# A change to a kernel

A Trainium2 kernel in Tile for eight cores. Each change is traced through the code before it is run; then its result is given, and at the end why.

## The inputs

From the reference program:

~~~python
D_MODEL = 1024
BATCH = 1
SEQ = 1024
DEPTH = 1
D_ATTN = D_MODEL // 2
HEAD_DIM_A = 64
N_HEADS_A = D_ATTN // HEAD_DIM_A
DILATED_BRANCHES = ((128, 1), (512, 4), (2048, 16))
BAND_BLOCK = 128
D_MLSTM = D_MODEL // 2
N_HEADS_M = 4
HEAD_DIM_M = D_MLSTM // N_HEADS_M
CONV_WIDTH = 4
MLSTM_CHUNK = 128
D_MIX = D_ATTN + D_MLSTM
PROJ_WIDTHS = (D_ATTN, D_ATTN, D_ATTN, D_MLSTM, D_MLSTM, D_MLSTM, N_HEADS_M, N_HEADS_M)
N_EXPERTS = 32
TOP_K = 4
D_EXPERT = D_MODEL
SWIGLU_LIMIT = 7.0
SWIGLU_ALPHA = 1.702
MOE_BLOCK = 128
DEEPNORM_ALPHA = (2 * DEPTH) ** 0.25
DEEPNORM_BETA = (8 * DEPTH) ** -0.25
LN_EPS = 1e-5
RMS_EPS = 1e-6
kernel_name = "hymba_dilated_mlstm_moe_deepnorm"
~~~

The reference program's inputs, by name, type and shape, before any split over the cores:

~~~text
x: bfloat16 [1, 1024, 1024]
w_in: bfloat16 [1, 1024, 3080]
conv_w: bfloat16 [1, 4, 512]
conv_b: bfloat16 [1, 512]
w_mq: bfloat16 [1, 4, 128, 128]
w_mk: bfloat16 [1, 4, 128, 128]
b_igate: bfloat16 [1, 4]
b_fgate: bfloat16 [1, 4]
mnorm_g: bfloat16 [1, 512]
w_out: bfloat16 [1, 1024, 1024]
ln1_g: bfloat16 [1, 1024]
ln1_b: bfloat16 [1, 1024]
w_router: bfloat16 [1, 1024, 32]
b_router: bfloat16 [1, 32]
w_gate: bfloat16 [1, 32, 1024, 1024]
b_gate: bfloat16 [1, 32, 1024]
w_up: bfloat16 [1, 32, 1024, 1024]
b_up: bfloat16 [1, 32, 1024]
w_down: bfloat16 [1, 32, 1024, 1024]
b_down: bfloat16 [1, 32, 1024]
ln2_g: bfloat16 [1, 1024]
ln2_b: bfloat16 [1, 1024]
~~~

## The kernel

This version passes the check below. Parts that the changes do not touch are left out, as marked.

~~~python
import numpy as np
import concourse.bass as bass
from concourse import mybir
from concourse.replica_groups import PhysicalAddress, get_dma_mask_from_physical, logical_to_physical_core_id
BF = mybir.dt.bfloat16
F32 = mybir.dt.float32
U32 = mybir.dt.uint32
I32 = mybir.dt.int32
CAP = 256
SYNC = mybir.DependencyInfo(mybir.DependencyClass.Sync, mybir.DependencyReason.SCHED_ONLY)
ALU = mybir.AluOpType
ACT = mybir.ActivationFunctionType
# ... lines 13 to 37 left out
def _consts():
# ... lines 39 to 54 left out
    perm2 = [(f == 4 * (p % 32) + r) for r in range(4)]
    perm3 = [(f == 8 * (p % 16) + b) for b in range(8)]
    own2 = (np.arange(4)[None, :] == p // 32)
    own3 = (np.arange(8)[None, :] == p // 16)
# ... lines 59 to 67 left out
def kernel(tc, ins, outs):
# ... lines 69 to 78 left out
    pid = nc.partition_id()
    hd = pid // 2
# ... lines 81 to 83 left out
    with tc.sbuf_pool(name="wpool", bufs=4) as wpool, tc.sbuf_pool(name="keep", bufs=1) as keep, tc.sbuf_pool(name="b16", bufs=2) as b16p:
        psc = tc.psum_pool(name="ps", bufs=6)
        psp = psc.__enter__()
        poc = tc.psum_pool(name="po", bufs=2)
        pop = poc.__enter__()
        def ps(dt=F32, shape=None):
            return psp.tile(shape or [128, 512], dt, name="ps", tag="ps")
# ... lines 91 to 94 left out
        idb = idt[:]
# ... lines 96 to 105 left out
        own2 = cb[:, 1568:1572]
        own3 = cb[:, 1572:1580]
        perm2 = cb[:, 1580:2092].rearrange("p (r f) -> p r f", r=4)
        perm3 = cb[:, 2092:3116].rearrange("p (r f) -> p r f", r=8)
        idf = cf[:, 0:128]
        tri_f = cf[:, 128:256]
        ones_f = cf[:, 256:384]
# ... lines 113 to 121 left out
        brt = keep.tile([128, 32], BF, name="brt")
        cols = keep.tile([128, 128], F32, name="cols")
# ... lines 124 to 131 left out
        mx_ = mix.__enter__()
        b2c = tc.sbuf_pool(name="b2", bufs=16)
        b2p = b2c.__enter__()
        f4c = tc.sbuf_pool(name="f4", bufs=2)
        f4p = f4c.__enter__()
        ptp = tc.sbuf_pool(name="ptp", bufs=3)
        ptpool = ptp.__enter__()
        s2c = tc.sbuf_pool(name="s2", bufs=4)
        s2p = s2c.__enter__()
        def b2t(shape, name):
            return b2p.tile(shape, BF, name=name, tag="b2")
# ... lines 143 to 145 left out
        zt = b2t([128, 1024], "zt")
        nc.vector.memset(zt[:], 0.0)
        spin = ps()
        def keep_busy(n, src):
            for i in range(n):
                nc.tensor.matmul(spin[:], src[:, 0:128], src[:, 0:512], start=True, stop=True, skip_group_check=True)
# ... lines 152 to 156 left out
        xT = b16p.tile([128, 8, 1024], BF, name="xT", tag="b16")
        ws = mx_.tile([128, 8, 392], BF, name="ws")
        def wcol(c0, n, o):
            src = w_in[0, :, bass.ds(c0, n)].rearrange("(k p) c -> p k c", p=128)
            nc.sync.dma_start(out=ws[:, :, o:o + n], in_=src, allow_slow_non_contiguous=True)
# ... lines 162 to 165 left out
        wcol(pid * 64, 64, 0)
        wcol(pid * 64 + 512, 64, 64)
        for t in range(4, 8):
            xload(t)
        wcol(hd * 128 + 1536, 128, 256)
        nc.sync.dma_start(out=ws[:, :, 384:392], in_=w_in[0, :, 3072:3080].rearrange("(k p) c -> p k c", p=128), allow_slow_non_contiguous=True)
        for o, nm, k in ((0, "b_gate", 32), (32, "b_up", 32), (64, "b_down", 32), (96, "mnorm_g", 4), (100, "ln1_g", 8), (108, "ln1_b", 8),
                         (116, "conv_w", 4), (120, "conv_b", 1)):
            src = ins[nm][0]
            if len(src.shape) == 2:
                src = src.rearrange("a b -> (a b)")
            nc.scalar.dma_start(out=rows[o:o + k, :], in_=src.rearrange("(k p) -> k p", p=128))
        big = mx_.tile([128, 2], BF, name="big")
        nc.scalar.dma_start(out=big[:, 0:1], in_=ins["b_igate"][0].partition_broadcast(128), allow_slow_non_contiguous=True)
        nc.scalar.dma_start(out=big[:, 1:2], in_=ins["b_fgate"][0].partition_broadcast(128), allow_slow_non_contiguous=True)
        nc.sync.dma_start(out=cb[:, 0:NM], in_=cbf_d[:, 0:NM])
        nc.sync.dma_start(out=cf[:], in_=cf_d[:, :])
        wcol(pid * 64 + 1024, 64, 128)
        wcol(pid * 64 + 2048, 64, 192)
# ... lines 185 to 190 left out
        wr = mx_.tile([128, 8, 32], BF, name="wr")
        nc.sync.dma_start(out=wr[:], in_=ins["w_router"][0].rearrange("(k p) c -> p k c", p=128))
        nc.sync.dma_start(out=brt[:], in_=ins["b_router"][0].partition_broadcast(128))
        nc.sync.dma_start(out=xo[:], in_=x[0, bass.ds(pid * 128, 128), :])
        def xpose(t):
            p = ps(BF, [128, 8, 128])
            for d in range(8):
                nc.tensor.transpose(p[:, d, :], xs[:, t, 128 * d:128 * d + 128], idb)
            (nc.vector.tensor_copy if t % 2 else nc.scalar.copy)(xT[:, :, 128 * t:128 * t + 128], p[:])
        def proj(o, n, h):
            p = ps()
            for d in range(8):
                nc.tensor.matmul(p[0:n, :], ws[:, d, o:o + n], xT[:, d, 512 * h:512 * h + 512], start=d == 0, stop=d == 7)
            return p
        xm = b2t([128, 1028], "xm")
# ... lines 206 to 210 left out
        pcol = ps(BF, [128, 128])
        nc.tensor.transpose(pcol[:], rows[:], idb)
        nc.vector.tensor_copy(cols[:], pcol[:])
        bge = cols[:, 0:32].rearrange("p (e k) -> p e k", e=4)
        bue = cols[:, 32:64].rearrange("p (e k) -> p e k", e=4)
        bde = cols[:, 64:96].rearrange("p (e k) -> p e k", e=4)
        g1c = cols[:, 100:108]
        b1c = cols[:, 108:116]
        qT = b2t([65, 1024], "qT")
        kT = b2t([65, 1024], "kT")
        nc.gpsimd.memset(kT[64:65, :], -1.0)
        nc.gpsimd.memset(qT[64:65, :], 0.0)
        def qkproj(h):
            p = proj(0, 128, h)
            nc.scalar.copy(qT[0:64, 512 * h:512 * h + 512], p[0:64, :])
            nc.vector.tensor_copy(kT[0:64, 512 * h:512 * h + 512], p[64:128, :])
        mxs = mx_.tile([128, 24], BF, name="mxs")
        def s4(tl, r, b0, n):
            return tl[:, bass.ds(r + 512 * b0, n, step=4)]
        def s8(tl, b):
            return tl[:, bass.ds(b, 128, step=8)]
        def score(o, q, k, mask, first):
            nc.tensor.matmul(o, idb, mask, start=first, stop=False, skip_group_check=True)
            nc.tensor.matmul(o, q, k, start=False, stop=True, skip_group_check=True)
        def p1_local(g):
            p = ps(F32, [128, 2, 256])
            for i in range(2):
                b = 2 * g + i
                qb = qT[:, 128 * b:128 * b + 128]
                if b == 0:
                    score(p[:, i, 128:256], qb, kT[:, 0:128], m_cur, True)
                else:
                    score(p[:, i, :], qb, kT[:, 128 * b - 128:128 * b + 128], m_prev_cur, i == 0)
            if g == 0:
                nc.vector.reduce_max(mxs[:, 0:1], p[:, 0, 128:256], axis=AX.X)
                nc.vector.reduce_max(mxs[:, 1:2], p[:, 1, :], axis=AX.X)
            else:
                nc.vector.reduce_max(mxs[:, 2 * g:2 * g + 2], p[:], axis=AX.X)
        def p1_four():
            p = ps(F32, [128, 4, 128])
            for r in range(4):
                score(p[:, r, :], s4(qT, r, 0, 128), s4(kT, r, 0, 128), m_cur, r == 0)
            nc.vector.reduce_max(mxs[:, 8:12], p[:], axis=AX.X)
        def p1_four2(g):
            p = ps(F32, [128, 2, 256])
            for i in range(2):
                r = 2 * g + i
                score(p[:, i, :], s4(qT, r, 1, 128), s4(kT, r, 0, 256), m_prev_cur, i == 0)
            nc.vector.reduce_max(mxs[:, 12 + 2 * g:14 + 2 * g], p[:], axis=AX.X)
        def p1_eight(g):
            p = ps(F32, [128, 4, 128])
            for i in range(4):
                b = 4 * g + i
                score(p[:, i, :], s8(qT, b), s8(kT, b), m_blk, i == 0)
            nc.vector.reduce_max(mxs[:, 16 + 4 * g:20 + 4 * g], p[:], axis=AX.X)
# ... lines 266 to 270 left out
        for w in range(4):
            nc.vector.tensor_scalar(dg[:, w, :], idb, cols[:, 116 + w:117 + w], None, ALU.mult)
        wo = b16p.tile([128, 8, 1024], BF, name="wo", tag="b16")
        nc.sync.dma_start(out=wo[0:64], in_=ins["w_out"][0, 0:512, :].rearrange("(s p) c -> p s c", p=64))
        nc.sync.dma_start(out=wo[64:128], in_=ins["w_out"][0, 512:1024, :].rearrange("(s p) c -> p s c", p=64))
        for tl, nm in ((g1, "ln1_g"), (b1, "ln1_b"), (g2, "ln2_g"), (b2, "ln2_b")):
            nc.sync.dma_start(out=tl[:], in_=ins[nm][0].partition_broadcast(128))
        wts = {}
        def load_w(i, pool, halves=(0, 1)):
            e, nm = i // 3, ("w_gate", "w_up", "w_down")[i % 3]
            if (e, nm) not in wts:
                wts[e, nm] = pool.tile([128, 8, 1024], BF, name="wt", tag="b16" if pool is b16p else "wt")
            return [nc.sync.dma_start(out=wts[e, nm][:, 4 * hf:4 * hf + 4, :],
                                      in_=ins[nm][0, e, 512 * hf:512 * hf + 512, :].rearrange("(k p) c -> p k c", p=128)) for hf in halves]
        for i in range(4):
# ... lines 286 to 321 stand in the diff
        xcT = b2t([128, 1024], "xcT")
        cneg = cols[:, 121:122]
        nc.vector.tensor_scalar(cneg, cols[:, 120:121], -1.0, None, ALU.mult)
        def conv(h):
            hs = slice(512 * h, 512 * h + 512)
            pc = ps()
            for w in range(4):
                nc.tensor.matmul(pc[:], dg[:, w, :], xm[:, 1 + w + 512 * h:1 + w + 512 * h + 512], start=w == 0, stop=w == 3)
            sg = s2p.tile([128, 512], F32, name="sg", tag="s2")
            nc.scalar.activation(sg[:], pc[:], ACT.Exp, scale=-1.0, bias=cneg)
            nc.scalar.activation(sg[:], sg[:], ACT.Ln, bias=1.0)
            nc.scalar.activation(sg[:], sg[:], ACT.Exp, scale=-1.0)
            nc.vector.scalar_tensor_tensor(xcT[:, hs], pc[:], cols[:, 120:121], sg[:], ALU.add, ALU.mult)
        vT = b2t([128, 1024], "vT")
        def vproj(h):
            p = proj(128, 128, h)
            nc.scalar.copy(vT[:, 512 * h:512 * h + 512], p[:])
        va = mx_.tile([128, 3, 8, 128], BF, name="va")
# ... lines 340 to 358 stand in the diff
        wcol_ = mx_.tile([128, 8], F32, name="wcol_")
# ... lines 360 to 372 stand in the diff
            nc.vector.tensor_tensor_scan(Bb[:, 4 * h:4 * h + 4, :].rearrange("p c t -> p (c t)"), pbb[:].rearrange("p c t -> p (c t)"),
# ... lines 374 to 380 stand in the diff
            for h in range(2):
                Xh = s2p.tile([128, 4, 128], F32, name="X", tag="s2")
                Rh = s2p.tile([128, 4, 128], F32, name="R", tag="s2")
                for c in range(4):
                    nc.vector.scalar_tensor_tensor(Xh[:, c, :], mTf, bj[:, 4 * h + c:4 * h + c + 1], Bb[:, 4 * h + c, :], ALU.add, ALU.subtract)
                c0 = 1 if h == 0 else 0
                nc.gpsimd.tensor_tensor(Rh[:, c0:4, :], Bend[:, 4 * h + c0 - 1:4 * h + 3].unsqueeze(2).to_broadcast([128, 4 - c0, 128]), Bb[:, 4 * h + c0:4 * h + 4, :], ALU.subtract)
                Xs.append(Xh)
# ... lines 389 to 421 stand in the diff
            (nc.scalar.copy if h else nc.vector.tensor_copy)(qT[64:65, 512 * h:512 * h + 512], p[0:1, :])
        po = [pop.tile([128, 512], F32, name=f"po{h}", tag="po") for h in range(2)]
        opened = [True, True]
        def pv(h, o, vt, pt):
            nc.tensor.matmul(o, vt, pt, start=opened[h], stop=False, skip_group_check=True)
            opened[h] = False
        units = []
        for b in range(8):
            n = 256 if b < 7 else 128
            units.append((kT[:, 128 * b:128 * b + 128], qT[:, 128 * b:128 * b + n], mT_cur_next[:, 0:n], va[:, 0, b, :],
                          [(128 * b + 128 * i, 1) for i in range(n // 128)], n))
        for b in range(8):
            units.append((s8(kT, b), s8(qT, b), mT_blk, va[:, 2, b, :], b, 128))
        for r in range(4):
            for b in range(2):
                n = 256 if b == 0 else 128
                units.append((s4(kT, r, b, 128), s4(qT, r, b, n), mT_cur_next[:, 0:n], va[:, 1, 2 * r + b, :],
                              [(r + 512 * (b + i), 4) for i in range(n // 128)], n))
        groups = []
        cur, tot = [], 0
        for u in units:
            if tot + u[5] > 512:
                groups.append((cur, tot))
                cur, tot = [], 0
# ... lines 446 to 457 stand in the diff
                        pv(h, po[h][:, bass.ds(outsl, 64, step=8)], vt, pt[:, off + 64 * h:off + 64 * h + 64])
                else:
                    for i, (s0, stp) in enumerate(outsl):
                        pv(s0 // 512, po[s0 // 512][:, bass.ds(s0 % 512, 128, step=stp)], vt, pt[:, off + 128 * i:off + 128 * i + 128])
        qm = b2t([128, 1024], "qm")
        km = b2t([128, 1024], "km")
        kt = b2t([128, 8, 128], "kt")
        def qkm(h):
            hs = slice(512 * h, 512 * h + 512)
            p = ps()
            nc.tensor.matmul(p[:], wmqk[:, 0, :], xcT[:, hs], start=True, stop=True)
            nc.scalar.mul(qm[:, hs], p[:], 128.0 ** -0.5)
            p = ps()
            nc.tensor.matmul(p[:], wmqk[:, 1, :], xcT[:, hs], start=True, stop=True)
            nc.vector.tensor_copy(km[:, hs], p[:])
            p = ps(F32, [128, 4, 128])
# ... lines 474 to 482 stand in the diff
                    nc.tensor.matmul(pm[:, g, :], wom[:, d, 128 * g:128 * g + 128], xTo[:, d, :], start=d == 0, stop=d == 7)
            tho = s2p.tile([128, 4, 128], F32, name="tho", tag="s2")
# ... lines 485 to 521 stand in the diff
            for c in range(4 * h, min(7, 4 * h + 4)):
                if c == 0:
# ... lines 524 to 551 stand in the diff
                nc.tensor.matmul(p[:, c % 4, :], vm[:, c, :], PT[:, c, :], start=c % 4 == 0, stop=c == 0, skip_group_check=True)
                if c:
                    nc.tensor.matmul(p[:, c % 4, :], Cb[:, c, :], qs[:, c, :], start=False, stop=True, skip_group_check=True)
            pv_ = p[:].rearrange("p c t -> p (c t)")
            dn = s2p.tile([64, 512], F32, name="dn", tag="s2")
            nc.scalar.activation(dn[:], pv_[64:128], ACT.Abs)
            nc.scalar.activation(dn[:], dn[:], ACT.Ln, bias=eps30[:])
# ... lines 559 to 570 stand in the diff
            nc.tensor.matmul(warm[:], idb, snd[:, 0:512], start=True, stop=True, skip_group_check=True)
        rcv = b2t([128, 8, 128], "rcv")
        with tc.collective(replica_groups=GROUPS, shared_outs=[rcv[:]], sems=1) as cc:
            inc = cc.remote_dma_broadcast_einops(rcv[:], snd[:].rearrange("p (s t) -> p s t", s=8), remote_sem=cc.sems[0],
                                                 rearrange="R p S t -> S p R t")
            cc.wait_inc(cc.sems[0], inc, acquire=[rcv[:]])
        epsr = mx_.tile([128, 1], F32, name="epsr")
        nc.vector.memset(epsr[:], 1e-6)
        sq = b2t([128, 8, 128], "sq")
        sqi = nc.vector.tensor_tensor(sq[64:128], rcv[64:128], rcv[64:128], ALU.mult)
        hz = nc.sync.dma_start(out=hall[1024:1280, :].rearrange("(t p) c -> p t c", p=128), in_=zt[:].unsqueeze(1).to_broadcast([128, 2, 1024]))
        zeros = [nc.sync.dma_start(out=ypart[hh][0:1024, :].rearrange("(t p) c -> p t c", p=128), in_=zt[:, 0:512].unsqueeze(1).to_broadcast([128, 8, 512]))
                 for hh in range(2)]
        for dma in [hz] + zeros:
            tc.add_manual_dep(dma.ins, sqi.ins.name, SYNC, reason="the exchange of the features goes first")
        pss = ps(F32, [128, 4, 128])
        for h in range(4):
            for i in range(2):
                nc.tensor.matmul(pss[:, h, :], ones_o[64:128, :], sq[64:128, 2 * h + i, :], start=(h == 0 and i == 0), stop=i == 1, skip_group_check=True)
        for i in range(5):
            nc.tensor.matmul(warm[:], idb, rcv[:, 0:4, :], start=True, stop=True, skip_group_check=True)
        rs = b2t([128, 4, 128], "rs")
        rsl = s2p.tile([128, 4, 128], F32, name="rsl", tag="s2")
        nc.scalar.activation(rsl[64:128], pss[64:128], ACT.Ln, bias=epsr[64:128])
        nc.scalar.activation(rs[64:128], rsl[64:128], ACT.Exp, scale=-0.5)
# ... lines 596 to 602 stand in the diff
        hT = f4t([128, 8, 128], "hT")
        z = f4t([128, 1024], "z")
        for h in range(2):
            hs = slice(512 * h, 512 * h + 512)
            py = ps()
            for s in range(8):
                nc.tensor.matmul(py[:], rc2[:, s, :], wo[:, s, hs], start=s == 0, stop=s == 7)
            nc.vector.scalar_tensor_tensor(z[:, hs], xo[:, hs], ALPHA, py[:], ALU.mult, ALU.add)
            nc.vector.bn_stats(st1[:, h, :], z[:, hs])
            pt_ = ps(F32, [128, 4, 128])
            for d in range(4):
                nc.tensor.transpose(pt_[:, d, :], z[:, 512 * h + 128 * d:512 * h + 128 * d + 128], idf)
            nc.scalar.copy(hT[:, 4 * h:4 * h + 4], pt_[:])
        load_w(4, b16p, (0,))
        pl = ps(F32, [128, 32])
        for d in range(8):
            nc.tensor.matmul(pl[:], hT[:, d, :], gwr[:, d, :], start=d == 0, stop=d == 7)
# ... lines 620 to 622 left out
        nc.scalar.activation(rstd1[:], mv1[:, 1:2], ACT.Ln, bias=epsl[:])
        nc.scalar.activation(rstd1[:], rstd1[:], ACT.Exp, scale=-0.5)
# ... lines 625 to 627 left out
        nc.vector.scalar_tensor_tensor(zg1[:], z[:], mv1[:, 0:1], g1[:], ALU.subtract, ALU.mult)
        lg = mx_.tile([128, 32], F32, name="lg")
        nc.vector.scalar_tensor_tensor(lg[:], cg[:], nmu[:], pl[:], ALU.mult, ALU.add)
        nc.vector.scalar_tensor_tensor(lg[:], lg[:], rstd1[:], cbr[:], ALU.mult, ALU.add)
        for h in range(2):
            hs = slice(512 * h, 512 * h + 512)
            nc.vector.scalar_tensor_tensor(hb[:, hs], zg1[:, hs], rstd1[:], b1[:, hs], ALU.mult, ALU.add)
# ... lines 635 to 639 left out
        last_exp = nc.scalar.activation(ex[:], lg[:], ACT.Exp, bias=nm[:])
# ... lines 641 to 646 left out
        with tc.issue_after(last_g.ins):
            nc.vector.scalar_tensor_tensor(hres[:], zg1[:], rstd1[:], b1[:], ALU.mult, ALU.add)
# ... lines 649 to 651 left out
        s2c.__exit__(None, None, None)
        ptp.__exit__(None, None, None)
        f4c.__exit__(None, None, None)
        b2c.__exit__(None, None, None)
        mix.__exit__(None, None, None)
        poc.__exit__(None, None, None)
        psc.__exit__(None, None, None)
        with tc.sbuf_pool(name="w2", bufs=1) as w2, tc.sbuf_pool(name="moe", bufs=1) as mo, tc.sbuf_pool(name="moe2", bufs=2) as mo2, \
                tc.sbuf_pool(name="sp", bufs=3) as sp, \
                tc.psum_pool(name="psg", bufs=2) as psg, tc.psum_pool(name="psd", bufs=4) as psd, tc.psum_pool(name="pst", bufs=2) as pst:
            NE = (mybir.EngineType.PE, mybir.EngineType.DVE, mybir.EngineType.Activation)
            bias3 = mo.tile([128, 96], F32, name="bias3")
            nc.scalar.copy(bias3[:], cols[:, 0:96])
            nc.scalar.activation(bias3[:, 32:64], cols[:, 32:64], ACT.Identity, bias=1.0)
# ... lines 666 to 683 left out
            def slots(S, pidx, e, h, k0):
                for r in range(8):
                    nc.tensor.matmul(pidx, S[:, r, 128 * h:128 * h + 128], V[:, r, e, :], start=(r == 0 and h == 0), stop=r == 7,
                                     skip_group_check=True)
            def index(sx, ixo, gto, ac, n=2):
                nc.vector.tensor_tensor(ac, sx[:, 0:n, 4], slot_neg[:, 0:n], ALU.mult)
                nc.vector.tensor_tensor(ac, ac, sx[:, 0:n, 0], ALU.add)
                nc.vector.tensor_tensor(sx[:, 0:n, 4], sx[:, 0:n, 1], slot_hi[:, 0:n], ALU.add)
                nc.vector.tensor_tensor(ixo, ac, sx[:, 0:n, 4], ALU.add)
                nc.vector.tensor_tensor(gto, sx[:, 0:n, 2], sx[:, 0:n, 3], ALU.add)
            with tc.collective(replica_groups=GROUPS, shared_outs=[gall[:], hall[0:1024, :]], sems=3) as cc:
                i0 = cc.remote_dma_broadcast_einops(hall[0:1024, 0:256], hb[:, 0:256], remote_sem=cc.sems[2], repeat="R p c -> S (R p) c")
                i1 = cc.remote_dma_broadcast_einops(gall[:], gts[:], remote_sem=cc.sems[0], repeat="R p c -> S p R c")
                i2 = cc.remote_dma_broadcast_einops(hall[0:1024, 256:1024], hb[:, 256:1024], remote_sem=cc.sems[1], repeat="R p c -> S (R p) c")
# ... lines 698 to 700 left out
            nc.vector.tensor_copy(G4[:], gall[:, :, bass.ds(pid * 4, 4)])
# ... lines 702 to 704 left out
            pp = pst.tile([128, 8, 4], F32, name="pp", tag="pst")
            nc.tensor.matmul(pp[:], tri_s, M4[:], start=True, stop=False, skip_group_check=True)
            for r in range(7):
                nc.tensor.matmul(pp[:, r + 1:8, :], ones_b, M4[:, r:r + 1, :].to_broadcast([128, 7 - r, 4]), start=False, stop=r == 6, skip_group_check=True)
# ... lines 709 to 711 left out
            nc.vector.scalar_tensor_tensor(pos[:], pp[:], 1.0, M4[:], ALU.add, ALU.mult)
            nc.vector.tensor_copy(V[:, :, :, 2], G4[:])
            nc.vector.tensor_tensor(V[:, :, :, 3], G4[:], V[:, :, :, 2], ALU.subtract)
            nc.vector.tensor_scalar(cnt[:, 0:4], pcn[:], 1.0, float(CAP), ALU.max, ALU.min)
            nc.vector.reduce_max(cnt[:, 4:5], pcn[:], axis=AX.X)
            def onehot(e, S, r0, r1):
                for r in range(r0, r1):
                    nc.vector.tensor_scalar(S[:, r, :], iota_c, pos[:, r, e:e + 1], None, ALU.is_equal)
            def find(e, S, sx):
                pidx = psd.tile([128, 2, 5], F32, name="pidx", tag="psd")
                for h in range(2):
                    slots(S, pidx[:, h, :], e, h, 0)
# ... lines 724 to 727 left out
            def new_S():
                return sp.tile([128, 8, CAP], BF, name="S"), mo2.tile([128, 2, 5], F32, name="sx")
            def gather(k):
                return nc.gpsimd.indirect_dma_start(out=xg[k][:], out_offset=None, in_=hall[:, :],
                                                    in_offset=bass.IndirectOffsetOnAxis(ap=ix[:, k:k + 1], axis=0))
            def dyn(ap, rr, eng):
                return ap.shape_from_register(rr[eng]) if rr else ap
            def tr(xs_, both=True):
                xgT = mo2.tile([128, 8, CAP], BF, name="xgT")
                evict = []
                for h, xh in enumerate(xs_):
                    p = pst.tile([128, 8, 128], BF, name="pt", tag="pst")
                    for d in range(8):
                        nc.tensor.transpose(p[:, d, :], xh[:, 128 * d:128 * d + 128], idb)
                    evict.append((xgT[:, :, 128 * h:128 * h + 128], p))
                def finish():
                    for o, p in evict:
                        if both:
                            nc.vector.tensor_copy(o[:, 0:4], p[:, 0:4])
                            nc.scalar.copy(o[:, 4:8], p[:, 4:8])
# ... lines 748 to 750 left out
            def gu(W3, bias, t, xgT, W, rr, pre=(), post=()):
                p = psg.tile([128, 2, CAP], F32, name="pg", tag="psg")
                for j in range(2):
                    for d in range(8):
                        nc.tensor.matmul(dyn(p[:, j, 0:W], rr, "PE"), W3(j, t)[:, d], dyn(xgT[:, d, 0:W], rr, "PE"),
                                         start=(j == 0 and d == 0), stop=d == 7, skip_group_check=True)
# ... lines 757 to 759 left out
                nc.vector.tensor_scalar(dyn(g, rr, "DVE"), dyn(p[:, 0, 0:W], rr, "DVE"), bias(0, t), 7.0, ALU.add, ALU.min)
                nc.scalar.activation(dyn(u, rr, "ACT"), dyn(p[:, 1, 0:W], rr, "ACT"), ACT.Identity, bias=bias(1, t))
# ... lines 762 to 764 left out
            def pair(t0, t1, W):
                g, u, s = gw[:, t0:t1, 0:W], uw[:, t0:t1, 0:W], sw[:, t0:t1, 0:W]
# ... lines 767 to 769 left out
            def gate_up(W3, bias, xgT, W, rr, mid=lambda t: None, last=lambda: None):
# ... lines 771 to 773 left out
                for t in range(8):
                    gu(W3, bias, t, xgT, W, rr, pre.get(t, ()), post.get(t, ()))
# ... lines 776 to 779 left out
            def dn(W3, bias, dts, W, rr):
                pd = {}
                def mm(dt, ts):
                    if dt not in pd:
                        pd[dt] = psd.tile([128, 512], F32, name="pd", tag="psd")
                    for t in ts:
                        nc.tensor.matmul(dyn(pd[dt][:, 0:W], rr, "PE"), W3(2, dt)[:, t], dyn(sw[:, t, 0:W], rr, "PE"),
                                         start=t == 0, stop=t == 7)
                def out_(dt):
                    nc.scalar.activation(dyn(yw[:, dt, 0:W], rr, "ACT"), dyn(pd[dt][:, 0:W], rr, "ACT"), ACT.Identity, bias=bias(2, dt))
# ... lines 790 to 797 left out
            def fin(e, c, blocks):
                prev = dve = mul = None
                for h, gcol, icol, ye in blocks:
                    p = pst.tile([128, 4, 128], BF, name="pf", tag="pst")
                    for d in range(4):
                        nc.tensor.transpose(p[:, d, :], yw[:, 4 * c + d, 128 * h:128 * h + 128], idb)
# ... lines 804 to 808 left out
                    sc = nc.gpsimd.indirect_dma_start(out=ypart[c][:, :], out_offset=bass.IndirectOffsetOnAxis(ap=icol, axis=0),
# ... lines 810 to 816 left out
            S0 = sp.tile([128, 8, CAP], BF, name="S")
# ... lines 818 to 826 left out
            with tc.If(nmax > CAP):
                with tc.For_i(0, 24, 1) as k:
                    left = nc.values_load(rem[:].rearrange("o a b -> o (a b)")[:, bass.ds(k, 1)], min_val=-1024, max_val=1024,
                                          skip_runtime_bounds_check_because="a count of the 1024 tokens less a multiple of 128 up to 896")
                    with tc.If(left > 0):
# ... lines 832 to 842 left out
                        S = sp.tile([128, 8, CAP], BF, name="S")
# ... lines 844 to 860 left out
                            p = psg.tile([128, 2, CAP], F32, name="pg", tag="psg")
# ... lines 862 to 881 left out
            def early():
# ... lines 883 to 885 left out
                S, sx = new_S()
# ... lines 887 to 903 left out
            engs = {"PE": nc.tensor, "DVE": nc.vector, "ACT": nc.scalar}
# ... lines 905 to 950 left out
            with tc.collective(replica_groups=GROUPS, shared_outs=[rsum[0][:], rsum[1][:]], shared_ins=[ypart[0][:, :], ypart[1][:, :]], sems=2) as cc:
                incs = []
                for c in range(2):
# ... lines 954 to 958 left out
                    incs.append(cc.remote_dma_broadcast_einops(rsum[c][:], ypart[c][0:1024, :], remote_sem=cc.sems[c],
# ... lines 960 to 1002 left out
            with tc.collective(replica_groups=GROUPS, shared_outs=[oall_[:]], sems=4) as cc:
                for arm in tc.SwitchCoreId([mybir.EngineType.Pool], n=128):
# ... lines 1005 to 1007 left out
                    for c in range(2 if rank else 0):
                        cs = slice(512 * c, 512 * c + 512)
                        cc.remote_dma(oall_[:, rank, cs], ob[:, cs], remote_sem=cc.sems[2 * (rank // 4) + c], pid=pa.pnc, routing_id=pa.rid, dma_engine_mask=mask)
                    if rank == 0:
                        for k in range(4):
                            n = 0
                            for r in range(max(1, 4 * (k // 2)), 4 * (k // 2) + 4):
                                src = logical_to_physical_core_id(arm.logical + r, arm.node_id_4)
# ... lines 1016 to 1020 left out
~~~

## The check

Each version is built for the chip and then run in the instruction-level simulator with its race detector on. The run must end, and the outputs must be finite and agree with the reference within bounds. A version can fail by a data race, a semaphore race, a deadlock, NaN or inf, wrong values, a read of memory that it has not written, or a refusal by the build. The simulator fills memory that was never written with NaN and refuses most reads of bytes that still belong to an earlier tile. Tile gives a tile its slot at its first write; tiles of one tag take their slots in the order in which the code first writes them, while other ready work may be reordered; a deadlock over slots is found when the kernel is built.

## Change 1, to the kernel above

~~~diff
--- before.py
+++ after.py
@@ -286,36 +286,46 @@
             load_w(i, wpool)
         zer = mx_.tile([128, 1], F32, name="zer")
         nc.gpsimd.memset(zer[:], 0.0)
-        def gates():
+        gs = mx_.tile([128, 5, 8], F32, name="gs")
+        gi, lf, gf, t1, lfp = (gs[:, i, :] for i in range(5))
+        bigf = mx_.tile([128, 2], F32, name="bigf")
+        GB = mx_.tile([128, 16], F32, name="GB")
+        bj, G = GB[:, 0:8], GB[:, 8:16]
+        spl = b2t([128, 1024], "spl")
+        T3, T3T, sel = spl[:, 0:48], spl[0:48, 128:256], spl[0:48, 256:272]
+        nc.vector.tensor_copy(bigf[:], big[:])
+        nc.vector.tensor_tensor(sel, idb[0:48, 0:16], idb[0:48, 16:32], ALU.add)
+        nc.vector.tensor_tensor(sel, sel, idb[0:48, 32:48], ALU.add)
+        def gates_pe():
             pg = ps(F32, [128, 8, 8])
             for t in range(8):
                 for d in range(8):
                     nc.tensor.matmul(pg[:, t, :], xT[:, d, 128 * t:128 * t + 128], ws[:, d, 384:392], start=d == 0, stop=d == 7)
-            gi = mx_.tile([128, 8], F32, name="gi")
-            gf = mx_.tile([128, 8], F32, name="gf")
-            bigf = mx_.tile([128, 2], F32, name="bigf")
-            nc.vector.tensor_copy(bigf[:], big[:])
-            nc.vector.tensor_scalar(gi[:], pg[:, :, bass.ds(hd, 1)].squeeze(2), bigf[:, 0:1], None, ALU.add)
-            nc.vector.tensor_scalar(gf[:], pg[:, :, bass.ds(hd + 4, 1)].squeeze(2), bigf[:, 1:2], None, ALU.add)
-            lf = mx_.tile([128, 8], F32, name="lf")
-            t1 = mx_.tile([128, 8], F32, name="t1")
-            nc.vector.scalar_tensor_tensor(t1[:], gf[:], -1.0, gf[:], ALU.mult, ALU.min)
-            nc.scalar.activation(t1[:], t1[:], ACT.Exp)
-            nc.scalar.activation(t1[:], t1[:], ACT.Ln, bias=1.0)
-            nc.vector.scalar_tensor_tensor(lf[:], gf[:], 0.0, t1[:], ALU.min, ALU.subtract)
-            return lf, gi, zer
-        def gates2(lf, gi, zer):
-            pG = ps(F32, [128, 8])
-            nc.tensor.matmul(pG[:], tri_f, lf[:], start=True, stop=False, skip_group_check=True)
-            lfp = mx_.tile([128, 8], F32, name="lfp")
+            return pg
+        def gates_lf(pg):
+            nc.vector.tensor_scalar(gi, pg[:, :, bass.ds(hd, 1)].squeeze(2), bigf[:, 0:1], None, ALU.add)
+            nc.vector.tensor_scalar(gf, pg[:, :, bass.ds(hd + 4, 1)].squeeze(2), bigf[:, 1:2], None, ALU.add)
+            nc.vector.scalar_tensor_tensor(t1, gf, -1.0, gf, ALU.mult, ALU.min)
+            nc.scalar.activation(t1, t1, ACT.Exp)
+            nc.scalar.activation(t1, t1, ACT.Ln, bias=1.0)
+            nc.vector.scalar_tensor_tensor(lf, gf, 0.0, t1, ALU.min, ALU.subtract)
             nc.vector.memset(lfp[:, 0:1], 0.0)
             nc.vector.tensor_tensor_scan(lfp[:, 1:8], lf[:, 0:7], zer[:].to_broadcast([128, 7]), 0.0, ALU.add, ALU.add)
-            nc.tensor.matmul(pG[:], ones_f, lfp[:], start=False, stop=True, skip_group_check=True)
-            G = mx_.tile([128, 8], F32, name="G")
-            nc.vector.tensor_copy(G[:], pG[:])
-            bj = mx_.tile([128, 8], F32, name="bj")
-            nc.vector.tensor_tensor(bj[:], gi[:], G[:], ALU.subtract)
-            return G, bj
+        def gates_sum():
+            pG = ps(F32, [128, 8])
+            nc.tensor.matmul(pG[:], tri_f, lf, start=True, stop=False, skip_group_check=True)
+            nc.tensor.matmul(pG[:], ones_f, lfp, start=False, stop=True, skip_group_check=True)
+            nc.vector.tensor_copy(G, pG[:])
+            nc.vector.tensor_tensor(bj, gi, G, ALU.subtract)
+            r1 = gs[:, 2:4, :].rearrange("p a b -> p (a b)")
+            nc.vector.tensor_copy(T3[:, 0:16], GB[:])
+            nc.vector.tensor_tensor(r1, GB[:], T3[:, 0:16], ALU.subtract)
+            nc.vector.tensor_copy(T3[:, 16:32], r1)
+            nc.vector.tensor_tensor(T3[:, 32:48], r1, T3[:, 16:32], ALU.subtract)
+        def gates_rows():
+            p = ps()
+            nc.tensor.matmul(p[0:48, 0:128], T3, idb, start=True, stop=True)
+            nc.vector.tensor_copy(T3T, p[0:48, 0:128])
         def xproj(h):
             p = proj(256, 128, h)
             nc.scalar.copy(xm[:, 4 + 512 * h:516 + 512 * h], p[:])
@@ -340,19 +350,20 @@
         vm = b2t([128, 8, 128], "vm")
         nc.gpsimd.memset(va[:, :, :, 64:128], 1.0)
         nc.gpsimd.memset(vm[:, :, 64:128], 1.0)
-        def vtok():
+        def vtok_a():
             p1 = ps(BF, [128, 8, 128])
             for t in range(8):
                 nc.tensor.transpose(p1[:, t, :], vT[:, 128 * t:128 * t + 128], idb)
             nc.scalar.copy(va[:, 0, :, 0:64], p1[:, :, 0:64])
-            nc.scalar.copy(vm[:, :, 0:64], p1[:, :, 64:128])
+            return p1
+        def vtok_b():
             p2 = ps(BF, [128, 2, 8, 64])
             for r in range(4):
                 for b in range(2):
                     nc.tensor.transpose(p2[:, 0, 2 * r + b, :], vT[0:64, bass.ds(r + 512 * b, 128, step=4)], idb[0:64, 0:64])
             for b in range(8):
                 nc.tensor.transpose(p2[:, 1, b, :], vT[0:64, bass.ds(b, 128, step=8)], idb[0:64, 0:64])
-            nc.scalar.copy(va[:, 1:3, :, 0:64], p2[:])
+            return p2
         Bb = mx_.tile([128, 8, 128], F32, name="Bb")
         negm = mx_.tile([64, 8, 128], F32, name="negm")
         Bend = mx_.tile([128, 8], F32, name="Bend")
@@ -360,13 +371,12 @@
         dcol = mx_.tile([128, 8], F32, name="dcol")
         Xs, Rs = [], []
         bcs = {}
-        bj_G = []
-        gms = []
         def bc_pe(h):
             bcs[h] = ps(F32, [128, 4, 128]), ps(F32, [128, 4, 128])
-            for src, pp in zip((bj_G[1], bj_G[0]), bcs[h]):
+            for k, pp in enumerate(bcs[h]):
                 for c in range(4):
-                    nc.tensor.matmul(pp[:, c, :], src[:, 4 * h + c:4 * h + c + 1].to_broadcast([128, 128]), idf, start=c == 0, stop=c == 3, skip_group_check=True)
+                    o = 8 * k + 4 * h + c
+                    nc.tensor.matmul(pp[:, c, :], sel[:, o:o + 1].to_broadcast([48, 128]), T3T, start=c == 0, stop=c == 3, skip_group_check=True)
         def bc_dve(h):
             pbb, pGb = bcs[h]
             carry = Bb[:, 3, 127:128] if h else zer[:]
@@ -374,7 +384,6 @@
                                          carry.to_broadcast([128, 512]), 0.0, ALU.max, ALU.max)
             nc.vector.scalar_tensor_tensor(negm[:, 4 * h:4 * h + 4, :], pGb[0:64], -1.0, Bb[0:64, 4 * h:4 * h + 4, :], ALU.mult, ALU.subtract)
         def bpost():
-            bj = bj_G[1]
             nc.vector.tensor_copy(Bend[:], Bb[:, :, 127])
             nc.vector.tensor_tensor(wcol_[:], bj[:], Bend[:], ALU.subtract)
             nc.vector.tensor_tensor(dcol[:, 1:8], Bend[:, 0:7], Bend[:, 1:8], ALU.subtract)
@@ -389,33 +398,20 @@
                 Rs.append(Rh)
         eps30 = mx_.tile([64, 1], F32, name="eps30")
         nc.vector.memset(eps30[:], 1e-30)
-        for g in range(4):
-            p1_local(g)
-        p1_four()
-        p1_four2(0)
-        vproj(0)
-        p1_four2(1)
-        p1_eight(0)
-        vproj(1)
-        p1_eight(1)
-        lf = gates()
         rh2 = mx_.tile([128, 8, 4], BF, name="rh2")
-        nc.vector.tensor_tensor(rh2[:], mxs[:, 8:16].unsqueeze(2).to_broadcast([128, 8, 4]), own2.unsqueeze(1).to_broadcast([128, 8, 4]), ALU.mult)
         rh3 = mx_.tile([128, 8, 8], BF, name="rh3")
-        nc.vector.tensor_tensor(rh3[:], mxs[:, 16:24].unsqueeze(2).to_broadcast([128, 8, 8]), own3.unsqueeze(1).to_broadcast([128, 8, 8]), ALU.mult)
-        pmx = ps(F32, [128, 2, 8])
-        for r in range(4):
-            for b in range(2):
-                nc.tensor.matmul(pmx[:, 0, 4 * b:4 * b + 4], perm2[:, r, :], rh2[:, 4 * b + r, :], start=r == 0 and b == 0, stop=r == 3, skip_group_check=True)
-        for b in range(8):
-            nc.tensor.matmul(pmx[:, 1, :], perm3[:, b, :], rh3[:, b, :], start=False, stop=b == 7, skip_group_check=True)
-        vtok()
-        xproj(0)
         mt = mx_.tile([128, 8], F32, name="mt")
         mtb = mx_.tile([128, 8], BF, name="mtb")
-        nc.vector.tensor_tensor(mt[:], mxs[:, 0:8], pmx[:, 0, :], ALU.max)
-        nc.vector.tensor_tensor(mtb[:], mt[:], pmx[:, 1, :], ALU.max)
-        for h in range(2):
+        def rowmax():
+            pmx = ps(F32, [128, 2, 8])
+            for r in range(4):
+                for b in range(2):
+                    nc.tensor.matmul(pmx[:, 0, 4 * b:4 * b + 4], perm2[:, r, :], rh2[:, 4 * b + r, :], start=r == 0 and b == 0, stop=r == 3, skip_group_check=True)
+            for b in range(8):
+                nc.tensor.matmul(pmx[:, 1, :], perm3[:, b, :], rh3[:, b, :], start=False, stop=b == 7, skip_group_check=True)
+            nc.vector.tensor_tensor(mt[:], mxs[:, 0:8], pmx[:, 0, :], ALU.max)
+            nc.vector.tensor_tensor(mtb[:], mt[:], pmx[:, 1, :], ALU.max)
+        def maxrow(h):
             p = ps()
             for b in range(4):
                 nc.tensor.matmul(p[0:1, 128 * b:128 * b + 128], mtb[:, 4 * h + b:4 * h + b + 1], idb, start=b == 0, stop=b == 3, skip_group_check=True)
@@ -446,12 +442,16 @@
             cur.append((u, tot))
             tot += u[5]
         groups.append((cur, tot))
-        def p2_group(cur, tot):
+        def S(g):
+            cur, tot = groups[g]
             p = ps()
             for (kk, qq, mm, vt, outsl, n), off in cur:
                 score(p[:, off:off + n], kk, qq, mm, off == 0)
             pt = ptpool.tile([128, 512], BF, name="pt")
             nc.scalar.activation(pt[:, 0:tot], p[:, 0:tot], ACT.Exp, scale=0.125)
+            groups[g] = cur, pt
+        def PV(g):
+            cur, pt = groups[g]
             for (kk, qq, mm, vt, outsl, n), off in cur:
                 if isinstance(outsl, int):
                     for h in range(2):
@@ -474,9 +474,9 @@
             for c in range(4):
                 nc.tensor.matmul(p[:, c, :], xcT[:, 512 * h + 128 * c:512 * h + 128 * c + 128], wmqk[:, 1, :], start=c == 0, stop=True, skip_group_check=True)
             nc.scalar.copy(kt[:, 4 * h:4 * h + 4, :], p[:])
-        def ogate():
-            xTo = b2t([128, 8, 128], "xTo")
-            nc.gpsimd.tensor_copy(xTo[:], xT[:, :, bass.ds(pid * 128, 128)])
+        xTo = b2t([128, 8, 128], "xTo")
+        gm = b2t([128, 8, 128], "gm")
+        def ogate_pe():
             pm = ps(F32, [128, 4, 128])
             for g in range(4):
                 for d in range(8):
@@ -485,37 +485,27 @@
             nc.scalar.activation(tho[:], pm[:], ACT.Exp, scale=-1.0)
             nc.scalar.activation(tho[:], tho[:], ACT.Ln, bias=1.0)
             nc.scalar.activation(tho[:], tho[:], ACT.Exp, scale=-1.0)
-            gm = b2t([128, 8, 128], "gm")
+            return tho
+        def ogate_mul(tho):
             for g in range(4):
                 for i in range(2):
-                    nc.gpsimd.tensor_scalar(gm[64:128, 2 * g + i, :], tho[64 * i:64 * i + 64, g, :], cols[64 * i:64 * i + 64, 96 + g:97 + g], None, ALU.mult)
-            return gm
+                    nc.vector.tensor_scalar(gm[64:128, 2 * g + i, :], tho[64 * i:64 * i + 64, g, :], cols[64 * i:64 * i + 64, 96 + g:97 + g], None, ALU.mult)
+        vw = b2t([128, 8, 128], "vw")
         E = b2t([128, 8, 128], "E")
         rq = b2t([128, 8, 128], "rq")
-        def erq():
-            for h in range(2):
-                c0 = 1 if h == 0 else 0
-                nc.scalar.activation(E[:, 4 * h:4 * h + 4, :], Xs[h][:], ACT.Exp)
-                nc.scalar.activation(rq[:, 4 * h + c0:4 * h + 4, :], Rs[h][:, c0:4, :], ACT.Exp)
-        steps = {
-            0: (lambda: xproj(1), lambda: conv(0)),
-            1: (lambda: conv(1), lambda: bj_G.extend(gates2(*lf)), lambda: bc_pe(0)),
-            2: (lambda: bc_dve(0), lambda: bc_pe(1), lambda: gms.append(ogate())),
-            3: (lambda: qkm(0), lambda: bc_dve(1)),
-            4: (lambda: bpost(), lambda: qkm(1)),
-            5: (lambda: erq(),),
-        }
-        for gi_, (cur, tot) in enumerate(groups):
-            p2_group(cur, tot)
-            for f in steps.get(gi_, ()):
-                f()
-        nc.scalar.activation(wcol_[:], wcol_[:], ACT.Exp)
-        nc.scalar.activation(dcol[:, 1:8], dcol[:, 1:8], ACT.Exp)
-        vw = b2t([128, 8, 128], "vw")
-        nc.gpsimd.tensor_tensor(vw[:], vm[:], wcol_[:].unsqueeze(2).to_broadcast([128, 8, 128]), ALU.mult)
+        def weights():
+            nc.scalar.activation(wcol_[:], wcol_[:], ACT.Exp)
+            nc.scalar.activation(dcol[:, 1:8], dcol[:, 1:8], ACT.Exp)
+            nc.gpsimd.tensor_tensor(vw[:], vm[:], wcol_[:].unsqueeze(2).to_broadcast([128, 8, 128]), ALU.mult)
+        def erq(h):
+            c0 = 1 if h == 0 else 0
+            nc.scalar.activation(E[:, 4 * h:4 * h + 4, :], Xs[h][:], ACT.Exp)
+            nc.scalar.activation(rq[:, 4 * h + c0:4 * h + 4, :], Rs[h][:, c0:4, :], ACT.Exp)
         C = f4t([128, 8, 128], "C")
         Cb = b2t([128, 8, 128], "Cb")
-        for h in range(2):
+        qs = b2t([128, 8, 128], "qs")
+        PT = b2t([128, 8, 128], "PT")
+        def state(h):
             p = ps(F32, [128, 4, 128])
             for c in range(4 * h, min(7, 4 * h + 4)):
                 nc.tensor.matmul(p[:, c % 4, :], kt[:, c, :], vw[:, c, :], start=c % 4 == 0, stop=True, skip_group_check=True)
@@ -524,28 +514,31 @@
                     nc.vector.tensor_copy(C[:, 1, :], p[:, 0, :])
                 else:
                     nc.vector.scalar_tensor_tensor(C[:, c + 1, :], C[:, c, :], dcol[:, c:c + 1], p[:, c % 4, :], ALU.mult, ALU.add)
-        nc.gpsimd.tensor_copy(Cb[:, 1:8], C[:, 1:8])
-        qs = b2t([128, 8, 128], "qs")
-        nc.vector.tensor_tensor(qs[:, 1:8], rq[:, 1:8], qm[:].rearrange("p (c t) -> p c t", c=8)[:, 1:8], ALU.mult)
-        PT = b2t([128, 8, 128], "PT")
-        for h in range(2):
+            a, b = (1, 5) if h == 0 else (5, 8)
+            nc.scalar.copy(Cb[:, a:b], C[:, a:b])
+        def qscale(h):
+            a, b = (1, 4) if h == 0 else (4, 8)
+            nc.gpsimd.tensor_tensor(qs[:, a:b], rq[:, a:b], qm[:].rearrange("p (c t) -> p c t", c=8)[:, a:b], ALU.mult)
+        def intra(h):
             p = ps(F32, [128, 4, 128])
             for c in range(4 * h, 4 * h + 4):
                 nc.tensor.matmul(p[:, c % 4, :], km[:, 128 * c:128 * c + 128], qm[:, 128 * c:128 * c + 128], start=c % 4 == 0, stop=True, skip_group_check=True)
             nc.vector.tensor_tensor(PT[:, 4 * h:4 * h + 4], p[:], E[:, 4 * h:4 * h + 4], ALU.mult)
         gb_wr = mx_.tile([128, 8, 64], F32, name="gb_wr")
         gwr = gb_wr[:, :, 0:32]
-        nc.gpsimd.tensor_tensor(gwr, wr[:], g1c.unsqueeze(2).to_broadcast([128, 8, 32]), ALU.mult)
-        nc.gpsimd.tensor_tensor(gb_wr[:, :, 32:64], wr[:], b1c.unsqueeze(2).to_broadcast([128, 8, 32]), ALU.mult)
-        pgb = ps(F32, [128, 64])
-        for d in range(8):
-            nc.tensor.matmul(pgb[:], ones_f, gb_wr[:, d, :], start=d == 0, stop=d == 7)
         cg = mx_.tile([128, 32], F32, name="cg")
         cbr = mx_.tile([128, 32], F32, name="cbr")
-        nc.vector.tensor_copy(cg[:], pgb[:, 0:32])
-        nc.vector.tensor_tensor(cbr[:], pgb[:, 32:64], brt[:], ALU.add)
+        def router_pool():
+            nc.gpsimd.tensor_tensor(gwr, wr[:], g1c.unsqueeze(2).to_broadcast([128, 8, 32]), ALU.mult)
+            nc.gpsimd.tensor_tensor(gb_wr[:, :, 32:64], wr[:], b1c.unsqueeze(2).to_broadcast([128, 8, 32]), ALU.mult)
+        def router_pe():
+            pgb = ps(F32, [128, 64])
+            for d in range(8):
+                nc.tensor.matmul(pgb[:], ones_f, gb_wr[:, d, :], start=d == 0, stop=d == 7)
+            nc.vector.tensor_copy(cg[:], pgb[:, 0:32])
+            nc.vector.tensor_tensor(cbr[:], pgb[:, 32:64], brt[:], ALU.add)
         snd = b2t([128, 1024], "snd")
-        for h in range(2):
+        def hm_out(h):
             hs = slice(512 * h, 512 * h + 512)
             p = ps(F32, [128, 4, 128])
             for c in range(4 * h, 4 * h + 4):
@@ -559,12 +552,89 @@
             nc.vector.tensor_tensor(dn[:], dn[:], negm[:].rearrange("p c t -> p (c t)")[:, hs], ALU.max)
             nc.scalar.activation(dn[:], dn[:], ACT.Exp, scale=-1.0)
             nc.vector.tensor_tensor(snd[64:128, hs], pv_[0:64], dn[:], ALU.mult)
-        for h in range(2):
+        def la_out(h):
             hs = slice(512 * h, 512 * h + 512)
             la = s2p.tile([64, 512], F32, name="la", tag="s2")
             nc.scalar.activation(la[:], po[h][64:128, :], ACT.Ln)
             nc.scalar.activation(la[:], la[:], ACT.Exp, scale=-1.0)
             nc.vector.tensor_tensor(snd[0:64, hs], po[h][0:64, :], la[:], ALU.mult)
+        assert len(groups) == 10, len(groups)
+        mm_ = tc.manual_schedule(engines={mybir.EngineType.PE, mybir.EngineType.DVE, mybir.EngineType.Activation, mybir.EngineType.Pool})
+        mm_.__enter__()
+        vproj(0)
+        p1_local(0)
+        p1_local(1)
+        p1_local(2)
+        p1_local(3)
+        p1_four()
+        p1_four2(0)
+        p1_four2(1)
+        nc.vector.tensor_tensor(rh2[:], mxs[:, 8:16].unsqueeze(2).to_broadcast([128, 8, 4]), own2.unsqueeze(1).to_broadcast([128, 8, 4]), ALU.mult)
+        p1_eight(0)
+        p1_eight(1)
+        nc.vector.tensor_tensor(rh3[:], mxs[:, 16:24].unsqueeze(2).to_broadcast([128, 8, 8]), own3.unsqueeze(1).to_broadcast([128, 8, 8]), ALU.mult)
+        nc.gpsimd.tensor_copy(xTo[:], xT[:, :, bass.ds(pid * 128, 128)])
+        router_pool()
+        pg = gates_pe()
+        gates_lf(pg)
+        vproj(1)
+        rowmax()
+        gates_sum()
+        p1 = vtok_a()
+        maxrow(0)
+        maxrow(1)
+        gates_rows()
+        p2 = vtok_b()
+        nc.scalar.copy(va[:, 1:3, :, 0:64], p2[:])
+        S(0)
+        nc.scalar.copy(vm[:, :, 0:64], p1[:, :, 64:128])
+        bc_pe(0)
+        bc_dve(0)
+        S(1)
+        PV(0)
+        xproj(0)
+        bc_pe(1)
+        bc_dve(1)
+        S(2)
+        PV(1)
+        xproj(1)
+        bpost()
+        conv(0)
+        weights()
+        S(3)
+        PV(2)
+        conv(1)
+        erq(0)
+        S(4)
+        PV(3)
+        qkm(0)
+        tho = ogate_pe()
+        erq(1)
+        S(5)
+        PV(4)
+        qkm(1)
+        qscale(0)
+        state(0)
+        S(6)
+        PV(5)
+        ogate_mul(tho)
+        qscale(1)
+        state(1)
+        S(7)
+        PV(6)
+        intra(0)
+        S(8)
+        PV(7)
+        intra(1)
+        S(9)
+        PV(8)
+        router_pe()
+        PV(9)
+        la_out(0)
+        la_out(1)
+        hm_out(0)
+        hm_out(1)
+        mm_.__exit__(None, None, None)
         dump("snd", snd[:])
         warm = ps()
         for i in range(5):
@@ -596,7 +666,7 @@
         rc2 = b2t([128, 8, 128], "rc2")
         nc.gpsimd.tensor_copy(rc2[0:64], rcv[0:64])
         hm = b2t([128, 8, 128], "hm")
-        nc.vector.tensor_tensor(hm[64:128], rcv[64:128], gms[0][64:128], ALU.mult)
+        nc.vector.tensor_tensor(hm[64:128], rcv[64:128], gm[64:128], ALU.mult)
         nc.vector.tensor_tensor(rc2[64:128].rearrange("p (h i) t -> p h i t", i=2), hm[64:128].rearrange("p (h i) t -> p h i t", i=2),
                                 rs[64:128].unsqueeze(2).to_broadcast([64, 4, 2, 128]), ALU.mult)
         st1 = mx_.tile([128, 2, 6], F32, name="st1")
~~~

### Trace

1. Hunks in order.
 - Gates: `gs` [128,5,8], `bigf`, `GB` in `mx_`; `spl` is a new tile of tag "b2", sliced into `T3`, `T3T`, `sel`. `gates`/`gates2` become `gates_pe`, `gates_lf`, `gates_sum`, `gates_rows`, using tag "ps" tiles.
 - `vtok` is split in two, and two copies move out to the caller.
 - `bc_pe` takes bf16 `sel` and `T3T` over 48 partitions in place of fp32 columns with `idf`.
 - `bpost` reads `bj` from `GB`.
 - The row-maximum code becomes `rowmax` and `maxrow`.
 - `p2_group` is split into `S(g)` and `PV(g)`.
 - `xTo`, `gm`, `vw`, `qs`, `PT` are named earlier; `ogate_mul` moves from Pool to DVE; `erq`, `state`, `qscale`, `intra`, `hm_out` and `la_out` take `h`.
 - A `tc.manual_schedule` over PE, DVE, Activation and Pool lists the whole phase.
 - `gms[0]` becomes `gm`.

2. Gate values. `gi, lf, gf, t1, lfp` are rows 0 to 4 of `gs`. `r1 = gs[:, 2:4, :]` overwrites `gf` and `t1`. Are those still needed? Their last reader is the `lf` instruction in `gates_lf`, earlier on the same DVE and tracked by Tile. `lfp` is row 4 and `lf` row 1, so neither is hit. This closes.

3. Three-term split. `T3[:, 0:16]` is bf16 of `GB`, `T3[:, 16:32]` is bf16 of the remainder, and `T3[:, 32:48]` is what is left. `sel` sums three 16-wide identity blocks on 48 partitions, so column o is 1 at p = o, o+16, o+32. In `bc_pe`, `o = 8*k + 4*h + c`: k=0 picks `bj`, k=1 picks `G`, as `GB` lays them out. First o = 0, middle h=1, k=0, c=3 gives 7, last h=1, k=1, c=3 gives 15. `T3T` is T3 transposed by a matmul against `idb`, with output [48,128]. Three bf16 terms carry about 24 bits. `pbb, pGb = bcs[h]` matches k order. Values are right, and contraction over 48 partitions starting at 0 is legal.

4. Regions of `spl`. `T3` is columns 0 to 47, `T3T` 128 to 255, `sel` 256 to 271: disjoint. `sel` is written by the two DVE adds, `T3` before `gates_rows`, `T3T` before `bc_pe(0)`. No unwritten read.

5. Tag "ps", six slots. Does any point hold more than six? `p1` lives from `vtok_a` to `nc.scalar.copy(vm[:, :, 0:64], ...)` after `S(0)`. Between, `maxrow`, `gates_rows`, `vtok_b` and `S(0)` each take one. Their readers all stand earlier in the list than the next need that would exceed six: the two `maxrow` copies come before `gates_rows`. `bc_pe(0)` takes two, freed by `bc_dve(0)`. `po` has its own pool. Nothing circular.

6. Tag "b2", sixteen slots, in order of first write as printed: zt, xm, kT, qT, spl, vm, vT, xTo, xcT, vw, E, rq, qm, km, kt, qs make 16; Cb, gm, PT, snd follow. At Cb in `state(0)`, vT (last read in `vtok_b`), spl (last read in `bc_pe(1)`), xm (last read in `conv(1)`) and xTo (last read in `ogate_pe`) are past their last readers; xcT ended at `qkm(1)`. That gives five free for Cb, gm, PT, snd. Left-out lines could hold another tile of the tag, but the printed ones do not close a cycle.

7. Tag "s2": `s2c = tc.sbuf_pool(name="s2", bufs=4)`, unchanged. Its users are `sg` (`conv`), `X` and `R` (`bpost`), `tho`, `dn`, `la` and `rsl`. The old order ran `conv(0)` in step 0 and `conv(1)` in step 1, `ogate` in step 2, `bpost` in step 4, `erq` in step 5. The new list runs:
 - `xproj(1)`, `bpost()`, `conv(0)`, `weights()`, `S(3)`, `PV(2)`, `conv(1)`, `erq(0)`, ... `erq(1)`.
 No s2 tile is written before `bpost()`.

8. Slots by hand. `bpost`, h=0: `Xh` by the DVE `scalar_tensor_tensor` takes slot 0, `Rh` by the Pool subtraction slot 1. h=1: slots 2 and 3. All four are taken. The readers of those tiles are `nc.scalar.activation(E[...], Xs[h][:], ACT.Exp)` and `nc.scalar.activation(rq[...], Rs[h][:, c0:4, :], ACT.Exp)`, both in `erq(h)`. Nothing else printed reads them, so none is released before `erq(0)`.

9. `conv(0)` next: `sg = s2p.tile([128, 512], F32, name="sg", tag="s2")`, first write `nc.scalar.activation(sg[:], pc[:], ACT.Exp, scale=-1.0, bias=cneg)`. It is the fifth tile of the tag and needs one of X0, R0, X1, R1 released. The release of X0 depends on the ACT instruction of `erq(0)`.

10. Can `erq(0)` run ahead? Its inputs (X0, R0) are ready after `bpost`. The list stands within `tc.manual_schedule(engines={PE, DVE, Activation, Pool})`, where ACT keeps the written order: the Exp of `conv(0)`, its Ln and Exp, the `weights` Exps, the `S(3)` Exp, the three of `conv(1)`, then `erq(0)`. ScalarE's queue is strict FIFO, as the Trainium skill says in its PSUM page, so ACT stalled on `sg` never reaches `erq(0)`. The cycle is: `sg` waits for the release of X0, which waits for `erq(0)`, which stands behind `sg` on ACT.

11. Could X0's tile share something else or `sg` use another pool? The tags are both literally `tag="s2"` and the pool is the same `s2p`; the shapes are 2 KiB per partition each. The suspicion stands.

12. Remaining places. `tho` comes after `erq(0)`, which would have freed two slots. `ogate_mul` on DVE has one tensor input in SBUF and a [64,1] scalar on the same partitions as that input; legal. `qscale(0)` covers 1 to 3, with `rq` from `erq(0)`, `qm` from `qkm(0)`. `qscale(1)` covers 4 to 7 after `qkm(1)` and `erq(1)`. `state(0)` fills C 1 to 4 and copies `Cb[:, 1:5]`; `state(1)` fills 5 to 7 from `C[:, 4]`. `vm` is copied before `weights`. `maxrow` writes row 64 of `qT` before `S(0)`. `va[:, 1:3]` is filled before `PV(0)`. `hm_out` finds PT, Cb and qs written. No other fault.

13. Weighing. The only fault found is certain on the written order: four "s2" slots held by X and R while `sg` precedes `erq` on ACT. Slot deadlocks are found at build, before any values are computed. The forecast is a deadlock over the slots of tag "s2". What could undo the cycle of step 10 is a manual schedule that lets ACT leave the written order, which the name and engine set speak against.

Verdict before the run: it deadlocks (chance of passing: 4 in 100).

### Result

The version deadlocked.

~~~text
concourse.bass_interp.DeadlockException: Deadlock detected!
Tile sg_725 (needed by I-726, InstActivation from kernel.py::341) is waiting for a slot of tag 's2' of pool 's2' (bufs=4); all of that tag's slots are held by R_707, R_714, X_706, X_713.
Tile wt_1859 (needed by I-1860, InstDMACopy from kernel.py::283) is waiting for a slot of tag 'wt' (without tag= or offset=, a tile's tag is its name) of pool 'wpool' (bufs=4); all of that tag's slots are held by wt_334, wt_337, wt_340, wt_343.
If the tiles on a line above must be live at the same time, raise bufs= for their tag or give some of them another tag.
Core 0, ins I-727, InstActivation from kernel.py::342 deadlocked waiting for instruction I-726, InstActivation from kernel.py::341 to complete in instruction I-727
Core 0, ins I-728, InstActivation from kernel.py::343 deadlocked waiting for instruction I-727, InstActivation from kernel.py::342 to complete in instruction I-728
Core 0, ins I-729, InstTensorScalarPtr from kernel.py::344 deadlocked waiting for instruction I-726, InstActivation from kernel.py::341 to complete in instruction I-729
Core 0, ins I-729, InstTensorScalarPtr from kernel.py::344 deadlocked waiting for instruction I-728, InstActivation from kernel.py::343 to complete in instruction I-729
Core 0, ins I-730, InstActivation from kernel.py::497 deadlocked waiting for instruction I-728, InstActivation from kernel.py::343 to start in instruction I-730
Core 0, ins I-731, InstActivation from kernel.py::498 deadlocked waiting for instruction I-730, InstActivation from kernel.py::497 to start in instruction I-731
Core 0, ins I-732, InstTensorTensor from kernel.py::499 deadlocked waiting for instruction I-730, InstActivation from kernel.py::497 to complete in instruction I-732
Core 0, ins I-732, InstTensorTensor from kernel.py::499 deadlocked waiting for instruction I-729, InstTensorScalarPtr from kernel.py::344 to start in instruction I-732
[cut]
~~~

## Trying a fix

Steps 8 to 10 of the trace found it: `sg_725` waits on tag 's2' (bufs=4) held by X_706, R_707, X_713 and R_714, while `erq(0)` stands behind `conv(0)` on ACT. The 'wt' line likely follows from this stall. `erq(0)` must precede both convolutions; moving only `conv(0)` leaves `conv(1)` stuck.

~~~diff
--- before.py
+++ after.py
@@ -600,4 +600,5 @@
         xproj(1)
         bpost()
+        erq(0)
         conv(0)
         weights()
@@ -605,5 +606,4 @@
         PV(2)
         conv(1)
-        erq(0)
         S(4)
         PV(3)
~~~

`erq(0)` needs only X0 and R0, which `bpost` completes without ACT, and its reads release two "s2" slots. Both `sg` tiles and `tho` rotate through those two while X1 and R1 wait for `erq(1)`. E and rq now take "b2" slots before xcT and vw, but the first sixteen printed tiles stay the same set, and no space is added. The remaining risk is another slot cycle or race that this deadlock hid, or an unprinted tile. Chance of passing: 85 in 100.

The patched version passed the check.

The run confirms that reading X0 and R0 before the first `sg` ends the deadlock and that no second fault was hidden; the patched version was not run on a chip. "`erq(0)` must precede both convolutions" is too strong: `conv(0)` and `conv(1)` could both stand before `bpost()`. The patch cures the fault. It gives up starting `conv(0)` on ACT before the Exps of `erq(0)`, which wait for `bpost()`.

## Why change 1 failed

The rule that decides the case is that a new tile waits until a slot of its tag is released by that slot's last reader, and that an engine named in `tc.manual_schedule` keeps the written order. It comes from the code and the message.

Before the change, both `conv` calls came before `bpost`, `erq` followed in the next step before any further `s2` tile, and these engines were under no manual list.

On a chip. The build stops while the instructions are being ordered, so no program exists and nothing reaches a chip.

The trace in hindsight. Steps 7 to 10 decided it, and they hold.

The result settles the doubt left in step 13, whether a manual schedule lets ACT leave the written order: I-730 waits for I-728 to start. Until then, step 10 rested on the name and engine set of `tc.manual_schedule`, an inference about the builder; its FIFO citation describes the queue, not the ordering done at build. Step 6 rested partly on left-out lines that may hold further `b2` tiles; the pass of the patched version supports its conclusion, with E and rq first written earlier in that tag than the step lists. The trace named no second fault, and the run of the patched version showed none.

To carry over. When a change fixes the order of several engines by a manual schedule, walk each tag's slots through the new list: before every first write, count the tiles of that tag written so far whose last reader stands later on an engine that the write would block, or waits for work there. If they fill all of the tag's `bufs` slots, the order cannot be built.
